# LayerNorm statistics moved to a token-per-partition layout, widened back through the TensorEngine, with a reordered sum-of-squares loop

A Trainium2 kernel in raw Bass, reviewed for correctness before it was run.

## The reference

~~~python
import math
import jax, jax.numpy as jnp
from jax import lax
import numpy as np
D_MODEL = 1024
BATCH = 1
SEQ = 512
DEPTH = 2
DEC_BATCH = 8
DEC_SEQ = 8
PAST_LEN = 4096
PAGE_SIZE = 128
D_FF = 2752
DN_ALPHA = (2 * DEPTH) ** 0.25
DN_BETA = (8 * DEPTH) ** -0.25
LN_EPS = 1e-5
POOL_WIDTH = D_MODEL // 2
POOL_GROUPS = 4
POOL_GW = POOL_WIDTH // POOL_GROUPS
POOL_WINDOWS = (2, 4, 8, 16)
POOL_STATE = max(POOL_WINDOWS) - 1
GMLP_WIDTH = D_MODEL // 2
GMLP_HEADS = 4
GMLP_HD = GMLP_WIDTH // GMLP_HEADS
GMLP_CHUNK = 128
NSA_HEADS = 16
NSA_KV = 4
NSA_HPG = NSA_HEADS // NSA_KV
NSA_HD = 64
CMP_LEN = 32
CMP_STRIDE = 16
CMP_HIDDEN = 128
SEL_BLOCK = 64
N_SEL = 16
WINDOW = 512
SEL_QBLK = 16
WIN_QBLK = 128
kernel_name = "pool_gmlp_nsa_macaron_deepnorm_step"
def layer_norm(x, g, b):
    xf = x.astype(jnp.float32)
    mu = jnp.mean(xf, -1, keepdims=True)
    var = jnp.mean(jnp.square(xf - mu), -1, keepdims=True)
    return ((xf - mu) * lax.rsqrt(var + LN_EPS) * g + b).astype(x.dtype)
def swiglu(x, w_in, w_out):
    gate, up = jnp.split(x @ w_in, 2, axis=-1)
    return (jax.nn.silu(gate) * up) @ w_out
def alibi_slopes(n_heads):
    return 2.0 ** (-8.0 * (jnp.arange(n_heads, dtype=jnp.float32) + 1.0) / n_heads)
def masked_softmax(s, mask):
    s = jnp.where(mask, s.astype(jnp.float32), -1e30)
    m = jnp.max(s, -1, keepdims=True)
    e = jnp.where(mask, jnp.exp(s - m), 0.0)
    return e / jnp.maximum(jnp.sum(e, -1, keepdims=True), 1e-30)
def pool_gmlp_mixer(h, pos0, pool_past, w_in, pool_w, pool_scale, gm_ln_g, gm_ln_b, gm_ws, gm_b, w_out):
    B, T, _ = h.shape
    z = h @ w_in
    p = z[..., :POOL_WIDTH]
    u = z[..., POOL_WIDTH:POOL_WIDTH + GMLP_WIDTH]
    v = layer_norm(z[..., POOL_WIDTH + GMLP_WIDTH:], gm_ln_g, gm_ln_b)
    ext = jnp.concatenate([pool_past.astype(p.dtype), p], axis=1)
    ext32 = ext.astype(jnp.float32)
    csum = jnp.pad(jnp.cumsum(ext32, axis=1), ((0, 0), (1, 0), (0, 0)))
    hi = csum[:, POOL_STATE + 1:]
    tpos = pos0 + jnp.arange(T)
    means = []
    for g, w in enumerate(POOL_WINDOWS):
        ch = slice(g * POOL_GW, (g + 1) * POOL_GW)
        lo = csum[:, POOL_STATE + 1 - w:POOL_STATE + 1 - w + T, ch]
        cnt = jnp.minimum(w, tpos + 1).astype(jnp.float32)[None, :, None]
        means.append((hi[..., ch] - lo) / cnt)
    d = (jnp.concatenate(means, -1) - ext32[:, POOL_STATE:]).astype(h.dtype)
    a = jnp.einsum('btgc,gcd->btgd', d.reshape(B, T, POOL_GROUPS, POOL_GW), pool_w).reshape(B, T, POOL_WIDTH) * pool_scale
    C = min(T, GMLP_CHUNK)
    nc = T // C
    causal = jnp.tril(jnp.ones((C, C), dtype=bool))
    ws = jnp.where(causal, gm_ws[:, :C, :C], 0)
    mix = jnp.einsum('hts,bcshd->bcthd', ws, v.reshape(B, nc, C, GMLP_HEADS, GMLP_HD)) + gm_b[:, :C].T[None, None, :, :, None]
    gb = u * mix.reshape(B, T, GMLP_WIDTH)
    y = jnp.concatenate([a, gb], axis=-1) @ w_out
    return y, ext[:, -POOL_STATE:], v
def compress_blocks(x, pe, w1, b1, w2):
    B, L = x.shape[:2]
    rc = CMP_LEN // CMP_STRIDE
    nch = -(-L // CMP_STRIDE)
    xc = jnp.pad(x, ((0, 0), (0, nch * CMP_STRIDE - L), (0, 0), (0, 0))).reshape(B, nch, CMP_STRIDE, NSA_KV, NSA_HD)
    pe = pe.reshape(rc, CMP_STRIDE, NSA_HD)
    w1 = w1.reshape(rc, CMP_STRIDE, NSA_HD, CMP_HIDDEN)
    nb = nch - rc + 1
    hid = b1
    for r in range(rc):
        hid = hid + jnp.einsum('bcpgd,pdf->bcgf', xc[:, r:r + nb] + pe[r][:, None, :], w1[r])
    return jax.nn.gelu(hid) @ w2
def selection_importance(pc, nsb):
    rs = SEL_BLOCK // CMP_STRIDE
    rc = CMP_LEN // CMP_STRIDE
    nb = pc.shape[-1]
    pp = jnp.pad(pc, [(0, 0)] * (pc.ndim - 1) + [(rc - 1, rs * nsb - nb)])
    imp = None
    for n in range(rc):
        seg = pp[..., rc - 1 - n:rc - 1 - n + rs * nsb]
        part = seg.reshape(seg.shape[:-1] + (nsb, rs)).sum(-1)
        imp = part if imp is None else imp + part
    return imp
def nsa_mixer(h, pos0, cmp_past, slc_past, win_past, w_in, cmp_pe, cmp_w1, cmp_b1, cmp_w2, w_out):
    B, T, _ = h.shape
    qw = NSA_HEADS * NSA_HD
    kvw = 3 * 2 * NSA_KV * NSA_HD
    z = h @ w_in
    q = z[..., :qw].reshape(B, T, NSA_KV, NSA_HPG, NSA_HD)
    kv = z[..., qw:qw + kvw].reshape(B, T, 3, 2, NSA_KV, NSA_HD)
    gates = jax.nn.sigmoid(z[..., qw + kvw:].astype(jnp.float32)).reshape(B, T, 3, NSA_KV, NSA_HPG)
    kv_cmp, kv_slc, kv_win = kv[:, :, 0], kv[:, :, 1], kv[:, :, 2]
    tpos = pos0 + jnp.arange(T)
    slopes = alibi_slopes(NSA_HEADS).reshape(NSA_KV, NSA_HPG)
    scale = NSA_HD ** -0.5
    full_cmp = kv_cmp if cmp_past is None else jnp.concatenate([cmp_past, kv_cmp], axis=1)
    L = full_cmp.shape[1]
    kc = compress_blocks(full_cmp[:, :, 0], cmp_pe[0], cmp_w1[0], cmp_b1[0], cmp_w2[0])
    vc = compress_blocks(full_cmp[:, :, 1], cmp_pe[1], cmp_w1[1], cmp_b1[1], cmp_w2[1])
    nb = kc.shape[1]
    cend = jnp.arange(nb) * CMP_STRIDE + CMP_LEN - 1
    dist_c = tpos[:, None] - cend[None, :]
    s_c = jnp.einsum('btghd,bngd->bghtn', q, kc).astype(jnp.float32) * scale - slopes[:, :, None, None] * dist_c
    p_cmp = masked_softmax(s_c, dist_c >= 0)
    o_cmp = jnp.einsum('bghtn,bngd->btghd', p_cmp.astype(vc.dtype), vc)
    full_slc = kv_slc if slc_past is None else jnp.concatenate([slc_past, kv_slc], axis=1)
    nsb = -(-L // SEL_BLOCK)
    imp = selection_importance(jnp.sum(p_cmp, axis=2), nsb)
    jblk = jnp.arange(nsb)[None, :]
    jt = (tpos // SEL_BLOCK)[:, None]
    forced = (jblk == 0) | (jblk == jt) | (jblk == jt - 1)
    score = jnp.where(forced, jnp.inf, jnp.where(jblk <= jt, imp, -jnp.inf))
    n_sel = min(N_SEL, nsb)
    _, idx = lax.top_k(score, n_sel)
    idx = idx.transpose(0, 2, 1, 3)
    kvb = jnp.pad(full_slc, ((0, 0), (0, nsb * SEL_BLOCK - L), (0, 0), (0, 0), (0, 0)))
    kvb = kvb.reshape(B, nsb, SEL_BLOCK, 2, NSA_KV, NSA_HD).transpose(0, 4, 1, 2, 3, 5)
    bi = jnp.arange(B)[:, None, None, None]
    gi = jnp.arange(NSA_KV)[None, None, :, None]
    qb = SEL_QBLK if T % SEL_QBLK == 0 else T
    nq = T // qb
    def sel_block(args):
        q_b, i_b, t_b = args
        g = kvb[bi, gi, i_b].reshape(B, qb, NSA_KV, n_sel * SEL_BLOCK, 2, NSA_HD)
        kpos = (i_b[..., None] * SEL_BLOCK + jnp.arange(SEL_BLOCK)).reshape(B, qb, NSA_KV, n_sel * SEL_BLOCK)
        dd = t_b[None, :, None, None] - kpos
        s = jnp.einsum('bqghd,bqgkd->bqghk', q_b, g[..., 0, :]).astype(jnp.float32) * scale - slopes[None, None, :, :, None] * dd[:, :, :, None, :]
        pr = masked_softmax(s, (dd >= 0)[:, :, :, None, :])
        return jnp.einsum('bqghk,bqgkd->bqghd', pr.astype(g.dtype), g[..., 1, :])
    def to_blocks(a, blk, n):
        return a.reshape((B, n, blk) + a.shape[2:]).swapaxes(0, 1)
    o_slc = lax.map(sel_block, (to_blocks(q, qb, nq), to_blocks(idx, qb, nq), tpos.reshape(nq, qb)))
    o_slc = o_slc.swapaxes(0, 1).reshape(B, T, NSA_KV, NSA_HPG, NSA_HD)
    if win_past is None:
        ext = jnp.pad(kv_win, ((0, 0), (WINDOW, 0), (0, 0), (0, 0), (0, 0)))
        new_win = kv_win[:, -min(WINDOW, T):]
    else:
        wb = win_past.shape[1]
        buf = jnp.concatenate([win_past, kv_win], axis=1)
        new_win = buf[:, -wb:]
        ext = jnp.pad(buf, ((0, 0), (WINDOW - wb, 0), (0, 0), (0, 0), (0, 0)))
    wq = WIN_QBLK if T % WIN_QBLK == 0 else T
    nw = T // wq
    def win_block(args):
        q_b, c = args
        kvs = lax.dynamic_slice_in_dim(ext, c * wq, WINDOW + wq, axis=1)
        kpos = pos0 - WINDOW + c * wq + jnp.arange(WINDOW + wq)
        tq = pos0 + c * wq + jnp.arange(wq)
        dd = tq[:, None] - kpos[None, :]
        mask = (dd >= 0) & (dd < WINDOW) & (kpos[None, :] >= 0)
        s = jnp.einsum('bqghd,bkgd->bghqk', q_b, kvs[:, :, 0]).astype(jnp.float32) * scale - slopes[:, :, None, None] * dd
        pr = masked_softmax(s, mask)
        return jnp.einsum('bghqk,bkgd->bqghd', pr.astype(kvs.dtype), kvs[:, :, 1])
    o_win = lax.map(win_block, (to_blocks(q, wq, nw), jnp.arange(nw)))
    o_win = o_win.swapaxes(0, 1).reshape(B, T, NSA_KV, NSA_HPG, NSA_HD)
    o = (gates[:, :, 0, :, :, None] * o_cmp + gates[:, :, 1, :, :, None] * o_slc + gates[:, :, 2, :, :, None] * o_win)
    y = o.reshape(B, T, NSA_HEADS * NSA_HD).astype(h.dtype) @ w_out
    return y, kv_cmp, kv_slc, new_win
def trunk(x, pos0, pool_past, cmp_past, slc_past, win_past, w_ffn_in, w_ffn_out, ln_g, ln_b,
          w_in_even, pool_w, pool_scale, gm_ln_g, gm_ln_b, gm_ws, gm_b, w_out_even,
          w_in_odd, cmp_pe, cmp_w1, cmp_b1, cmp_w2, w_out_odd):
    for layer in range(DEPTH):
        x = layer_norm(DN_ALPHA * x + 0.5 * swiglu(x, w_ffn_in[layer, 0], w_ffn_out[layer, 0]), ln_g[layer, 0], ln_b[layer, 0])
        if layer % 2 == 0:
            y, pool_state, gm_v = pool_gmlp_mixer(x, pos0, pool_past, w_in_even, pool_w, pool_scale,
                                                  gm_ln_g, gm_ln_b, gm_ws, gm_b, w_out_even)
        else:
            y, cmp_rows, slc_rows, win_buf = nsa_mixer(x, pos0, cmp_past, slc_past, win_past, w_in_odd,
                                                       cmp_pe, cmp_w1, cmp_b1, cmp_w2, w_out_odd)
        x = layer_norm(DN_ALPHA * x + y, ln_g[layer, 1], ln_b[layer, 1])
        x = layer_norm(DN_ALPHA * x + 0.5 * swiglu(x, w_ffn_in[layer, 1], w_ffn_out[layer, 1]), ln_g[layer, 2], ln_b[layer, 2])
    return x, pool_state, gm_v, cmp_rows, slc_rows, win_buf
def setup_inputs(seed: int = 0) -> dict:
    key = jax.random.key(seed)
    ks = jax.random.split(key, 24)
    n_pages = PAST_LEN // PAGE_SIZE
    n_used = DEC_BATCH * n_pages
    n_phys = n_used + n_used // 4
    wb = min(WINDOW, PAST_LEN)
    def nrm(k, shape, s):
        return jax.random.normal(k, shape, jnp.float32) * s
    kv_scale = jnp.array([1.0, DN_BETA], jnp.float32)
    x_prompt = nrm(ks[0], (BATCH, SEQ, D_MODEL), 1.0)
    x_sample = nrm(ks[1], (DEC_BATCH, DEC_SEQ, D_MODEL), 1.0)
    state_l0_pool = nrm(ks[2], (DEC_BATCH, POOL_STATE, POOL_WIDTH), 1.0)
    cache_l1_cmp_kv = nrm(ks[3], (n_phys, PAGE_SIZE, 2, NSA_KV, NSA_HD), 1.0) * kv_scale[:, None, None]
    cache_l1_slc_kv = nrm(ks[4], (n_phys, PAGE_SIZE, 2, NSA_KV, NSA_HD), 1.0) * kv_scale[:, None, None]
    cache_l1_win_kv = nrm(ks[5], (DEC_BATCH, wb, 2, NSA_KV, NSA_HD), 1.0) * kv_scale[:, None, None]
    page_table = jax.random.permutation(ks[6], n_phys)[:n_used].reshape(DEC_BATCH, n_pages).astype(jnp.int32)
    w_ffn_in = nrm(ks[7], (DEPTH, 2, D_MODEL, 2 * D_FF), D_MODEL ** -0.5)
    w_ffn_out = nrm(ks[8], (DEPTH, 2, D_FF, D_MODEL), D_FF ** -0.5 * DN_BETA)
    ln_g = 1.0 + nrm(ks[9], (DEPTH, 3, D_MODEL), 0.02)
    ln_b = nrm(ks[10], (DEPTH, 3, D_MODEL), 0.02)
    w_in_even = nrm(ks[11], (D_MODEL, POOL_WIDTH + 2 * GMLP_WIDTH), D_MODEL ** -0.5)
    pool_w = nrm(ks[12], (POOL_GROUPS, POOL_GW, POOL_GW), POOL_GW ** -0.5)
    pool_scale = 1.0 + nrm(ks[13], (POOL_WIDTH,), 0.1)
    gm_ln_g = 1.0 + nrm(ks[14], (GMLP_WIDTH,), 0.02)
    gm_ln_b = nrm(ks[15], (GMLP_WIDTH,), 0.02)
    gm_ws = nrm(ks[16], (GMLP_HEADS, GMLP_CHUNK, GMLP_CHUNK), GMLP_CHUNK ** -0.5)
    gm_b = 1.0 + nrm(ks[17], (GMLP_HEADS, GMLP_CHUNK), 0.1)
    w_out_even = nrm(ks[18], (POOL_WIDTH + GMLP_WIDTH, D_MODEL), (POOL_WIDTH + GMLP_WIDTH) ** -0.5 * DN_BETA)
    kq, kkv, kg = jax.random.split(ks[19], 3)
    wq = nrm(kq, (D_MODEL, NSA_HEADS * NSA_HD), D_MODEL ** -0.5)
    wkv = nrm(kkv, (D_MODEL, 3, 2, NSA_KV * NSA_HD), D_MODEL ** -0.5) * kv_scale[:, None]
    wg = nrm(kg, (D_MODEL, 3 * NSA_HEADS), D_MODEL ** -0.5)
    w_in_odd = jnp.concatenate([wq, wkv.reshape(D_MODEL, -1), wg], axis=1)
    cmp_pe = nrm(ks[20], (2, CMP_LEN, NSA_HD), 0.1)
    k1, k2 = jax.random.split(ks[21])
    cmp_w1 = nrm(k1, (2, CMP_LEN * NSA_HD, CMP_HIDDEN), (CMP_LEN * NSA_HD) ** -0.5)
    cmp_b1 = nrm(k2, (2, CMP_HIDDEN), 0.02)
    cmp_w2 = nrm(ks[22], (2, CMP_HIDDEN, NSA_HD), CMP_HIDDEN ** -0.5)
    w_out_odd = nrm(ks[23], (NSA_HEADS * NSA_HD, D_MODEL), (NSA_HEADS * NSA_HD) ** -0.5 * DN_BETA)
    return {"x_prompt": x_prompt, "x_sample": x_sample, "state_l0_pool": state_l0_pool,
            "cache_l1_cmp_kv": cache_l1_cmp_kv, "cache_l1_slc_kv": cache_l1_slc_kv,
            "cache_l1_win_kv": cache_l1_win_kv, "page_table": page_table,
            "w_ffn_in": w_ffn_in, "w_ffn_out": w_ffn_out, "ln_g": ln_g, "ln_b": ln_b,
            "w_in_even": w_in_even, "pool_w": pool_w, "pool_scale": pool_scale,
            "gm_ln_g": gm_ln_g, "gm_ln_b": gm_ln_b, "gm_ws": gm_ws, "gm_b": gm_b, "w_out_even": w_out_even,
            "w_in_odd": w_in_odd, "cmp_pe": cmp_pe, "cmp_w1": cmp_w1, "cmp_b1": cmp_b1, "cmp_w2": cmp_w2,
            "w_out_odd": w_out_odd}
def reference(x_prompt, x_sample, state_l0_pool, cache_l1_cmp_kv, cache_l1_slc_kv, cache_l1_win_kv, page_table,
              w_ffn_in, w_ffn_out, ln_g, ln_b, w_in_even, pool_w, pool_scale, gm_ln_g, gm_ln_b, gm_ws, gm_b,
              w_out_even, w_in_odd, cmp_pe, cmp_w1, cmp_b1, cmp_w2, w_out_odd):
    pool0 = jnp.zeros((x_prompt.shape[0], POOL_STATE, POOL_WIDTH), x_prompt.dtype)
    y_prompt, pool_p, _, cmp_p, slc_p, win_p = trunk(
        x_prompt, 0, pool0, None, None, None, w_ffn_in, w_ffn_out, ln_g, ln_b,
        w_in_even, pool_w, pool_scale, gm_ln_g, gm_ln_b, gm_ws, gm_b, w_out_even,
        w_in_odd, cmp_pe, cmp_w1, cmp_b1, cmp_w2, w_out_odd)
    db, n_pages = page_table.shape
    cmp_past = cache_l1_cmp_kv[page_table].reshape((db, n_pages * PAGE_SIZE) + cache_l1_cmp_kv.shape[2:])
    slc_past = cache_l1_slc_kv[page_table].reshape((db, n_pages * PAGE_SIZE) + cache_l1_slc_kv.shape[2:])
    y_sample, pool_s, gmv_s, cmp_s, slc_s, win_s = trunk(
        x_sample, n_pages * PAGE_SIZE, state_l0_pool, cmp_past, slc_past, cache_l1_win_kv,
        w_ffn_in, w_ffn_out, ln_g, ln_b,
        w_in_even, pool_w, pool_scale, gm_ln_g, gm_ln_b, gm_ws, gm_b, w_out_even,
        w_in_odd, cmp_pe, cmp_w1, cmp_b1, cmp_w2, w_out_odd)
    return (y_prompt, y_sample, pool_p, pool_s, gmv_s, cmp_p, slc_p, win_p, cmp_s, slc_s, win_s)
_drawn_inputs = setup_inputs
def setup_inputs(seed=0):
    import zlib
    import numpy as np
    out = dict(_drawn_inputs(seed))
    spreads = {}
    factors = {'pool_scale': 2.733,
     'gm_ln_g': 28.047,
     'gm_ln_b': 26.285,
     'cmp_pe': 6.198,
     'cmp_b1': 25.94,
     'gm_b': 3.058,
     'cache_l1_slc_kv': 2.679}
    for name, (base, spread) in spreads.items():
        noise = np.random.default_rng([zlib.crc32(name.encode()), seed]).standard_normal(out[name].shape)
        drawn = base * np.exp(spread * noise) if base else spread * noise
        out[name] = __import__('jax').numpy.asarray(drawn.astype(out[name].dtype))
    for name, factor in factors.items():
        out[name] = (out[name] * factor).astype(out[name].dtype)
    return out
~~~

## The kernel before

This version passed the check below.

Parts that the change does not touch are left out, as marked.

~~~python
from contextlib import ExitStack
import numpy as np
import concourse.bass as bass
from concourse import mybir
F32 = mybir.dt.float32
F32R = mybir.dt.float32r
I32 = mybir.dt.int32
ACT = mybir.ActivationFunctionType
ALU = mybir.AluOpType
AX = mybir.AxisListType
P = 128
DM = 1024
DK = DM // P
TP, DB, DT = 512, 8, 8
TS = DB * DT
T = TP + TS
TT = TP // P
TH = T // 2
TILES = [(i * P, P) for i in range(TT)] + [(TP, TS)]
FF = 2752
FT = -(-FF // P)
FL = FF - (FT - 1) * P
FH = FT // 2
FB = FH + DK
FW = FH * P
ALPHA = 4 ** 0.25
EPS = 1e-5
PW, NG = 512, 4
PAST = 15
EXT = PAST + TP + DB * (PAST + DT)
NH, KV, HPG, HD = 16, 4, 4, 64
HID = 128
PL = 4096
PAGE = 128
NPG = PL // PAGE
CS = 16
NCH = PL // CS
NB = NCH - 1
NBP = TP // CS - 1
NSB = PL // 64 + 1
WIN = 512
NEG = -1e30
STEPS = 41
RING = 4
RB = 2048
ROW = 2 * KV * HD
NLN = 6
ODD_SPLIT = 10
SP_BASE = [0, 2 * FB, 4 * FB, 6 * FB + ODD_SPLIT]
LN_OF = [0, 2, 3, 5]
MIX = [1, 4]
Y_BASE = [0, 16, 24, 40, 56, 64]
X_BASE = {1: 8, 2: 16, 3: 24, 4: 32}
def slope(head):
    return 2.0 ** (-8.0 * (head + 1) / NH)
def constants():
    parts = {}
    p = np.arange(P)[:, None]
    parts["ident"] = np.eye(P)
    parts["mean"] = np.full((P, P), 1.0 / DM)
    parts["tri"] = (p <= np.arange(P)[None, :]) * 1.0
    rep = np.zeros((P, TS))
    rep[:DT] = np.tile(np.eye(DT), (1, DB))
# ... lines 64 to 67 left out
    parts["rcnt"] = np.tile(np.concatenate([1.0 / np.minimum(w, np.arange(16) + 1) for w in (2, 4, 8, 16)])[None], (P, 1))
# ... lines 69 to 85 left out
    parts["spiece"] = np.tile(4.0 * np.arange(4)[None], (P, 2))
# ... lines 87 to 97 left out
    parts["uslope"] = np.tile(slope((u // 8 * 2 + u % 2) * 4 + u // 2 % 4)[None], (P, 1))
# ... lines 99 to 113 left out
def bass_hybrid_trunk_step(nc, a, consts, cdram, outs):
# ... lines 115 to 120 left out
    with ctx:
        at = [-(-nc.sbuf_base // 32) * 32]
        first_byte = {}
        def sb(name, shape, dt=F32, over=None, skip=0):
            size = 4 * int(np.prod(shape[1:]))
            if over is None:
# ... lines 127 to 131 left out
        def sem(name):
            return ctx.enter_context(nc.semaphore(name))
        CN = cdram.shape[1]
# ... lines 135 to 153 left out
        psum = ctx.enter_context(nc.psum_tensor("psum", [P, 4096], F32))
        ident = C("ident")
        def pair(z):
            return psum[:, z * 1024:z * 1024 + T]
        def halves(z):
            return psum[:, z * 1024:(z + 1) * 1024].rearrange("p (c n) -> p c n", c=2)[:, :, 0:TH]
        def hv(x):
            if len(x.shape) == 3:
                return x.rearrange("p o (c n) -> p (o c) n", c=2)
            return x.rearrange("p (c n) -> p c n", c=2)
        def bank(z, n=512):
            return psum[:, z * 512:z * 512 + n]
        ident_in = sem("ident_in")
        consts_in = sem("consts_in")
# ... lines 168 to 171 left out
        hi_ready = sem("hi_ready")
        lo_ready = sem("lo_ready")
        xt_psum = sem("xt_psum")
        xt_sb = sem("xt_sb")
        xt_first = sem("xt_first")
        silu_ready = sem("silu_ready")
        gu_free = sem("gu_free")
        h_ready = sem("h_ready")
        y_ready = sem("y_ready")
        y_sum = sem("y_sum")
        sq_ready = sem("sq_ready")
        sq_used = sem("sq_used")
        sums_ready = sem("sums_ready")
        stats_done = sem("stats_done")
        centred = sem("centred")
        mean_ready = sem("mean_ready")
        var_ready = sem("var_ready")
        std_ready = sem("std_ready")
        norm_ready = sem("norm_ready")
        x_full = sem("x_full")
        x_ready = sem("x_ready")
        dve_chain = sem("dve_chain")
        out_done = sem("out_done")
        gmv_out = sem("gmv_out")
        loc_in = sem("loc_in")
        z_ready = sem("z_ready")
        z_freeA = sem("z_freeA")
        z_freeD = sem("z_freeD")
        e_dif = sem("e_dif")
        v_var = sem("v_var")
        v_std = sem("v_std")
        blk_pos = {}
        nblk = 0
        for name, n in [("f0", 2 * FB), ("even", 10), ("f1", 2 * FB), ("f2", 2 * FB), ("odd", 15), ("f3", 2 * FB)]:
            blk_pos[name] = nblk
            nblk += n
        passed = sem("passed")
        def apart(eng):
            eng.sem_inc(passed, 1)
        def full_at(n):
            return 64 * (n // RING + 1)
        ext = big[:, 0:NG * EXT].rearrange("p (g n) -> p g n", g=NG)
        exs = ext[:, :, PAST + TP:].rearrange("p g (b s) -> p g b s", b=DB)
# ... lines 215 to 269 left out
        smask = w_["smask"].rearrange("p (h n) -> p h n", h=2)
        gre = w_["g2"].rearrange("p (u v g x) -> p u v g x", u=2, v=2, g=KV)
        pts = w_["pt"].rearrange("p (u n) -> p u n", u=2)
        kc = w_["kc"].rearrange("p (g n) -> p g n", g=2)
        l_ = cut(x_room[:, 4608:], [("w1c", 4096)])
        w1c = l_["w1c"].rearrange("p (v r k f) -> p v r k f", v=2, r=2, k=8)
        oc = w_["oc"].rearrange("p (a d) -> p a d", a=12)
        w2k = w_["w2k"].rearrange("p (g n) -> p g n", g=2)
        w2v = w_["w2v"]
        a_ = cut(act_tmp[:, :, :].rearrange("p s n -> p (s n)"),
                 [("pp", 264), ("ia", 65), ("ib", 65), ("madd", 65), ("m8", 16), ("kcb", P), ("peT", 32), ("b1", 2),
                  ("hb", 2), ("lp", 64), ("cm", 16), ("cl", 16), ("wts", 12), ("coef", 12), ("mx", 12), ("nb", 12),
                  ("ls", 12), ("tmp", 12), ("od", P)])
        kcb = a_["kcb"].rearrange("p (g n) -> p g n", g=2)
        s_ = cut(stat[:, :, :].rearrange("p i n -> p (i n)"), [("vcb", 512), ("ocs", 12 * HD), ("pst", 4 * 16)])
        vcb = s_["vcb"].rearrange("p (g n) -> p g n", g=2)
        ocs = s_["ocs"].rearrange("p (a d) -> p a d", a=12)
        ps_mx, ps_nb, ps_l, ps_cf = [s_["pst"][:, i * 16:(i + 1) * 16] for i in range(4)]
        extra = sb("extra", [P, RB])
        extra2 = sb("extra2", [P, RB])
        kst = [e[:, 0:5 * 256].rearrange("p (i n) -> p i n", i=5) for e in (extra, extra2)]
        cmp_slots = [ring[:, 0, :], extra[:, :]]
        slc_slots = [ring[:, 1, :], ring[:, 2, :], ring[:, 3, :], extra2[:, :]]
        idx = sb("idx", [P, 4, 2 * DB], I32)
        idx_cur = sb("idx_cur", [P, 4, 4], I32)[:, :, :]
        idx_first = sem("idx_first")
        idx_set = sem("idx_set")
        y_out = [sem("y_out0"), sem("y_out1")]
        y_tok = sem("y_tok")
        yt_psum = sem("yt_psum")
        ytok = big[:, 0:2 * DM].rearrange("p (i n) -> p i n", i=2)
        ptb = sb("ptb", [P, 2 * DB], I32)
        gscr = nc.dram_tensor("gate_rows", [DB, 48, DT], F32, kind="Internal").ap()
        n_in = sem("n_in")
        pt_in = sem("pt_in")
        idx_ready = sem("idx_ready")
        q_ready = sem("q_ready")
# ... lines 307 to 355 left out
        UNITS = units()
        NU = len(UNITS)
        AHEAD = NU // 2
        SU = 12
        WINC, CMPU, WINN, SLCN = range(4)
        COL = [1, 0] + list(range(2, SU))
        SEGS = [(3, SU), (1, 3)]
        CHUNK = {WINC: 0}
        CHUNK.update({4 + k: k + 1 for k in range(8)})
        R0 = 16 + 2 * TT
        SR = 32 + 18
# ... lines 367 to 371 left out
        def _(sp):
            def load_block(n, pieces):
# ... lines 374 to 381 left out
                for dst, src in pieces:
                    sp.dma_start(dst, src).then_inc(ring_full[n % RING], 64 // len(pieces))
            def kblock(w, c0, n, slot):
                return ring[:, slot, 0:DK * n].rearrange("p (k n) -> p k n", k=DK), \
                    w.rearrange("(k p) n -> p k n", p=P)[:, :, c0:c0 + n]
            def ffn_loads(l, i, f):
# ... lines 388 to 396 left out
                for h in range(2):
# ... lines 398 to 420 left out
                    for u in range(RING):
                        if f + h == 0 and u == 1:
                            sp.wait_ge(x_in, 16 * len(TILES))
                        w1_in(u, u)
                    for j in range(RING, FH):
# ... lines 426 to 485 left out
        def _(pool):
            def centre(ln):
                pool.wait_ge(mean_ready, ln + 1)
                for m in range(DK):
                    pool.tensor_tensor(yT[:, m, :], yT[:, m, :], stat[:, 0, :], ALU.subtract).then_inc(centred, 1)
            def low(F, u, slot, w):
                pool.wait_ge(hi_ready, F + 1)
                pool.tensor_tensor(w_sp[:, u % 2, 1, 0:w], ring[:, slot, 0:w], w_sp[:, u % 2, 0, 0:w].bitcast(F32),
                                   ALU.subtract).then_inc(lo_ready, 1)
            def ffn(f, ln=None):
                for h in range(2):
# ... lines 497 to 512 left out
            pool.dma_start(gms, gm_ws.rearrange("h t s -> t h s")).then_inc(loc_in, 16)
            pool.dma_start(gmb, gm_b.rearrange("(o h) t -> o h t", o=1).broadcast_to([P, NG, P])).then_inc(loc_in, 16)
            pool.dma_start(plw, pool_w.rearrange("g c d -> c g d")).then_inc(loc_in, 16)
            pool.dma_start(psc, pool_scale.rearrange("(g p) -> p g", p=P)).then_inc(loc_in, 16)
            pool.dma_start(lgg, gm_ln_g.rearrange("(o n) -> o n", o=1).broadcast_to([P, PW])).then_inc(loc_in, 16)
            pool.dma_start(lgb, gm_ln_b.rearrange("(o n) -> o n", o=1).broadcast_to([P, PW])).then_inc(loc_in, 16)
            pool.dma_start(past[0:DB * PAST, :], state_pool.rearrange("b s n -> (b s) n")).then_inc(loc_in, 16)
            pool.dma_start(pool_s[:, 0:PAST - DT, :], state_pool[:, DT:PAST, :]).then_inc(out_done, 16)
# ... lines 521 to 536 left out
            for g in range(16):
                if g == 8:
                    low_odd(3)
                pool.dma_start(ptb[g * 8:(g + 1) * 8, :], page_table.rearrange("(o b) (h g) -> g o (b h)", o=1, g=16)[g]
                               .broadcast_to([8, 2 * DB])).then_inc(pt_in, 16)
            low_odd(4)
            for g2 in range(2):
# ... lines 544 to 553 left out
            for c in range(6):
                r, v = c // 2, c % 2
                pool.wait_ge(kv_sb, c + 1)
                pool.dma_start(kv_dst[r][0][0].rearrange("(i p) k g d -> p i k (g d)", p=P)[:, :, v],
                               vtk[:, r - 1] if v and r else kst[c % 2][:, 0:TT]).then_inc(kv_out[c % 2], 16)
                pool.dma_start(kv_dst[r][1].rearrange("b t k g d -> b t k (g d)")[:, :, v],
                               kst[c % 2][TS:P, TT, :]).then_inc(kv_out[c % 2], 16)
                if 6 + c < ODD_SPLIT:
                    low_odd(6 + c)
# ... lines 563 to 571 left out
            for i in range(DB):
                pool.dma_start(gscr[i].rearrange("c t -> t c"), gates[i * DT:(i + 1) * DT, TT, :]).then_inc(g_scr, 16)
            pool.wait_ge(g_scr, 16 * DB)
            for r in range(3):
# ... lines 576 to 616 left out
        def _(act):
# ... lines 618 to 624 left out
            def high(f, U, full, done, slot, w=RB):
                act.wait_ge(ring_full[slot], full)
                if done is not None:
                    act.wait_ge(blk_done, done)
                act.activation(w_sp[:, U % 2, 0, 0:w], ring[:, slot, 0:w], ACT.Copy).then_inc(hi_ready, 1)
            def width(U):
                u = U % FB
# ... lines 632 to 642 left out
            for k in range(DK):
                act.wait_ge(xt_sb, k + 1)
                act.activation(x_hi[:, k, :], yT[:, k, :], ACT.Copy).then_inc(x_full, 1)
            high_at(0, 1)
            def ffn(f):
# ... lines 648 to 664 left out
                            high_at(f, FH + m + 2)
            def norm(ln, before=None, after=None):
                b = ln * DK
                y0 = Y_BASE[ln] + 2 + (DK if ln not in MIX else 0)
                def high_next(U):
                    if after == "odd":
                        high_odd(U)
                    else:
                        high_at(after, U)
                for m in range(DK):
                    if before is not None and m + 2 < DK:
                        high_at(before, FB + FH + m + 2)
                    act.wait_ge(y_sum, y0 + m + 1)
                    if m >= 3:
                        act.wait_ge(sq_used, ln * (DK - 1) + max(1, m - 3))
                    act.activation(tmp3[m % 3], yT[:, m, :], ACT.Square).then_inc(sq_ready, 1)
                if after is not None:
                    high_next(0)
                act.wait_ge(stats_done, 2 * ln + 1)
                act.activation(hv(stat[:, 0, :]), halves(0), ACT.Copy).then_inc(mean_ready, 1)
                act.wait_ge(var_ready, ln + 1)
                act.activation(stat[:, 2, :], stat[:, 1, :], ACT.Sqrt).then_inc(std_ready, 1)
                if after is not None:
                    high_next(1)
                if ln == 1:
                    act.wait_ge(out_done, 3 * 16)
                for m in range(DK):
                    act.wait_ge(norm_ready, b + m + 1)
                    g, c = lng[:, ln, m:m + 1], lnb[:, ln, m:m + 1]
                    if after is not None:
                        act.activation(x_hi[:, m, :], yT[:, m, :], ACT.Identity, bias=c, scale=g)
                    act.activation(yT[:, m, :], yT[:, m, :], ACT.Identity, bias=c, scale=g)\
                        .then_inc(x_ready if after is None else x_full, 1)
            ffn(0)
            act.wait_ge(consts_in, 16)
            act.wait_ge(ln_in, 32)
            norm(0, before=0)
            act.wait_ge(loc_in, 7 * 16)
            for h in range(NG):
                act.wait_ge(z_ready, 4 + h + 1)
                act.activation(hv(uT[:, h, :]), halves(h), ACT.Copy).then_inc(z_freeA, 1)
            for i, (t0, n) in enumerate(TILES):
                act.wait_ge(v_var, i + 1)
                act.activation(mv[0:n, i, 3:4], mv[0:n, i, 2:3], ACT.Sqrt).then_inc(v_std, 1)
            for g in range(NG):
                act.wait_ge(z_ready, 22 + g)
                act.activation(hv(cat[:, g, :]), halves((g + 1) % 4), ACT.Copy, scale=psc[:, g:g + 1]).then_inc(z_freeA, 1)
            norm(1, after=1)
            ffn(1)
# ... lines 714 to 716 left out
            for z in range(8):
                act.wait_ge(q_ready, z + 1)
                act.activation(hv(qT[:, z, :]), halves(z % 4), ACT.Copy, scale=C("qscale")[:, z:z + 1]).then_inc(q_free, 1)
                if z % 2 == 1:
                    high_odd(z // 2 + 2)
            for r in range(2):
                for i in range(2):
                    high_odd(6 + 2 * r + i)
                for gp in range(2):
                    z = 8 + 2 * r + gp
                    act.wait_ge(q_ready, z + 1)
                    act.activation(hv(kT[:, r, gp, :]), halves(3), ACT.Copy).then_inc(q_free, 1)
            act.wait_ge(q_ready, 13)
            act.activation(gates[:, 0:TT, :], bank(0, TT * 48).rearrange("p (i n) -> p i n", i=TT), ACT.Sigmoid)
            act.activation(gates[0:TS, TT, :], bank(0)[0:TS, TT * 48:(TT + 1) * 48], ACT.Sigmoid).then_inc(q_free, 1)
            def t_round(n, dst, src):
                act.wait_ge(t_ready, n + 1)
                act.activation(dst, src, ACT.Copy).then_inc(t_act, 1)
            def xtc_round(base, kt, v, half, width, bk=0):
                t_round(base, xTc[:, kt, v, :, half * P:half * P + width],
# ... lines 737 to 744 left out
            def pt_copy(n, u, rows, w):
                act.wait_ge(ptp_ready, n + 1)
                if not isinstance(rows, int):
                    act.activation(pts[0:rows[0], u, 0:P], bank(4 + u)[0:rows[0], 0:P], ACT.Copy)
                    act.activation(pts[0:rows[1], u, P:2 * P], bank(4 + u)[0:rows[1], P:2 * P], ACT.Copy).then_inc(pt_sb, 1)
                else:
                    act.activation(pts[0:rows, u, 0:w], bank(4 + u)[0:rows, 0:w], ACT.Copy).then_inc(pt_sb, 1)
            act.wait_ge(n_in, 9 * 16)
            act.wait_ge(hb_ready, 1)
# ... lines 754 to 771 left out
            def regroup_values(b, o, q, half):
                act.wait_ge(cmp_full[half], b * 64 + (o * 64 + 16 * (q + 1)))
                act.wait_ge(gre_free, b * 8 + (o * 8 + 4 + 2 * q + half + 1))
                act.activation(gre[:, half, 1].rearrange("c g (p d) -> c g p d", p=4),
                               cmp_slots[half].rearrange("c (p v g d) -> c v g p d", p=4, v=2, g=KV)[:, 1],
                               ACT.Copy).then_inc(cmp_freeA, 1)
            prompt_exp(0)
            pt_copy(0, 0, P, 512)
# ... lines 780 to 860 left out
        def _(dve):
# ... lines 862 to 866 left out
            for k in range(DK):
                dve.wait_ge(xt_psum, k + 1)
                dve.tensor_copy(yT[:, k, :], pair(k % 4)).then_inc(xt_sb, 1)
            dve.wait_ge(xt_sb, DK)
            for k in range(DK):
                dve.wait_ge(x_full, k + 1)
                dve.tensor_tensor(x_lo[:, k, :], yT[:, k, :], x_hi[:, k, :].bitcast(F32), ALU.subtract).then_inc(xt_first, 1)
            def add(scale, m, sem_, count):
                dve.wait_ge(sem_, count)
                y = hv(yT[:, m, :]) if isinstance(m, int) else hv(yT[:, bass.ds(m[0], 1), :])
                slot = m % 2 if isinstance(m, int) else m[1] % 2
                dve.scalar_tensor_tensor(y, y, scale, halves(2 + slot), ALU.mult, ALU.add).then_inc(y_sum, 1)
            def last_sums(ln, scale, sem_, count):
                y0 = Y_BASE[ln] + 2 + (DK if ln not in MIX else 0)
                def squares(m):
                    dve.wait_ge(sq_ready, ln * DK + m + 1)
                    first = act_tmp[:, 0, :] if m == 1 else stat[:, 1, :]
                    if m > 1:
                        dve.wait_ge(sq_used, ln * (DK - 1) + m - 1)
                    dve.tensor_tensor(stat[:, 1, :], first, tmp3[m % 3], ALU.add).then_inc(sq_used, 1)
                for m in range(DK):
                    add(scale, m, sem_, count + m + 1)
                    dve.wait_ge(y_sum, y0 + m + 1)
                    if m > 0:
                        first = yT[:, 0, :] if m == 1 else stat[:, 0, :]
                        step(dve.tensor_tensor(stat[:, 0, :], first, yT[:, m, :], ALU.add))
                    if m == DK - 1:
                        dve.sem_inc(sums_ready, 1)
                    if m > 1:
                        squares(m - 1)
                squares(DK - 1)
                dve.wait_ge(sq_used, (ln + 1) * (DK - 1))
                dve.sem_inc(sums_ready, 1)
            def ffn(f):
                for h in range(2):
                    c = f * FT + h * FH
                    n0 = blk_pos[f"f{f}"] + h * FB
                    def hidden(j, s, n=P):
                        dve.wait_ge(silu_ready, j + (c + 1))
                        gate = act_tmp[0:n, s, :].rearrange("p (c n) -> p c n", c=2)
                        up = halves(2 * s + (1 if n == P else 0))[0:n]
                        hh = hv(h_hi[0:n, bass.ds(j, 1), :])
                        dve.tensor_tensor(hh, gate, up, ALU.mult)
                        dve.wait_ge(h_ready, j + (c + 1))
                        dve.tensor_tensor(hv(tmp3[2][0:n]), gate, up, ALU.mult)\
                            .then_inc(gu_free, 1)
                        dve.wait_ge(gu_free, j + (c + 3))
                        dve.tensor_tensor(h_lo[0:n, bass.ds(j, 1), :], tmp3[2][0:n].rearrange("p (o n) -> p o n", o=1),
                                          h_hi[0:n, bass.ds(j, 1), :].bitcast(F32), ALU.subtract).then_inc(h_ready, 1)
                    with dve.Fori(0, FH // 2) as i:
                        for u in range(2):
                            hidden(i * 2 + u, u)
                    hidden(FH - 1, (FH - 1) % 2, P if h == 0 else FL)
                    if h == 0:
                        with dve.Fori(0, DK // 2) as i:
                            for u in range(2):
                                add(2 * ALPHA, (i * 2 + u, u), blk_done, i * 2 + (n0 + FH + u + 1))
                    else:
                        last_sums(LN_OF[f], 1.0, blk_done, n0 + FH)
            def norm(ln, eps):
                b = ln * DK
                def low(m):
                    dve.wait_ge(x_full, X_BASE[ln] + m + 1)
                    dve.tensor_tensor(x_lo[:, m, :], yT[:, m, :], x_hi[:, m, :].bitcast(F32), ALU.subtract)\
                        .then_inc(x_ready, 1)
                dve.wait_ge(mean_ready, ln + 1)
                step(dve.tensor_tensor(stat[:, 2, :], stat[:, 0, :], stat[:, 0, :], ALU.mult))
                dve.wait_ge(stats_done, 2 * ln + 2)
                step(dve.tensor_tensor(hv(stat[:, 1, :]), halves(1), hv(stat[:, 2, :]), ALU.subtract))
                dve.tensor_scalar(stat[:, 1, :], stat[:, 1, :], 0.0, eps, ALU.max, ALU.add).then_inc(var_ready, 1)
                dve.wait_ge(std_ready, ln + 1)
                step(dve.reciprocal(stat[:, 2, :], stat[:, 2, :]))
                for m in range(DK):
                    dve.wait_ge(centred, b + m + 1)
                    dve.tensor_tensor(yT[:, m, :], yT[:, m, :], stat[:, 2, :], ALU.mult).then_inc(norm_ready, 1)
                    if ln in X_BASE and m > 0:
                        low(m - 1)
                if ln in X_BASE:
                    low(DK - 1)
            ffn(0)
            norm(0, 4 * EPS)
            dve.wait_ge(consts_in, 16)
            dve.wait_ge(loc_in, 7 * 16)
            step(dve.memset(ext[:, :, 0:PAST], 0.0))
            for g in range(NG):
                dve.wait_ge(z_ready, g + 1)
                step(dve.tensor_copy(ext[:, g, PAST:PAST + TP], psum[:, g * 1024:g * 1024 + TP]))
                step(dve.tensor_copy(pnew[:, g, :], psum[:, g * 1024 + TP:g * 1024 + T]))
                dve.tensor_copy(exs[:, g, :, PAST:], psum[:, g * 1024 + TP:g * 1024 + T]
                                .rearrange("p (b t) -> p b t", b=DB)).then_inc(z_freeD, 1)
            dve.wait_ge(z_ready, 9)
            dve.tensor_tensor(wsT, bank(0).rearrange("p (h t) -> p h t", h=NG),
                              C("tri").rearrange("p (o t) -> p o t", o=1).broadcast_to([P, NG, P]),
                              ALU.mult).then_inc(z_freeD, 1)
            dve.wait_ge(z_ready, 10)
            for g in range(NG):
# ... lines 963 to 966 left out
            dve.tensor_tensor(wsB[0:TS], bank(4, NG * TS)[0:TS].rearrange("p (h t) -> p h t", h=NG),
                              C("bdiag")[0:TS].rearrange("p (o t) -> p o t", o=1).broadcast_to([TS, NG, TS]),
                              ALU.mult).then_inc(z_freeD, 1)
            dve.wait_ge(z_ready, 12)
            dve.tensor_copy(prow_p[0:PAST, :], bank(6)[0:PAST])
            dve.tensor_copy(prow_s[0:TS, :], bank(7)[0:TS]).then_inc(z_freeD, 1)
            def pooling(g):
# ... lines 974 to 985 left out
                dve.scalar_tensor_tensor(
                    d[:, TP:T].rearrange("p (b t) -> p b t", b=DB),
                    src[:, PAST + TP:].rearrange("p (b s) -> p b s", b=DB)[:, :, PAST:], 0.5 ** (g + 1),
                    exs[:, g, :, PAST:], ALU.mult, ALU.subtract).then_inc(e_dif, 1)
                dve.wait_ge(e_dif, g + 1)
            for i, (t0, n) in enumerate(TILES):
# ... lines 992 to 994 left out
                step(dve.bn_aggr(mv[0:n, i, 0:2], bns[0:n, i, :]))
                dve.tensor_scalar(mv[0:n, i, 2:3], mv[0:n, i, 1:2], EPS, None, ALU.add).then_inc(v_var, 1)
                dve.wait_ge(v_std, i + 1)
                step(dve.reciprocal(mv[0:n, i, 3:4], mv[0:n, i, 3:4]))
                step(dve.tensor_scalar(vtok[0:n, i, :], src, mv[0:n, i, 0:1], mv[0:n, i, 3:4],
                                       ALU.subtract, ALU.mult))
                step(dve.tensor_tensor(vtok[0:n, i, :], vtok[0:n, i, :], lgg[0:n], ALU.mult))
                dve.tensor_tensor(vtok[0:n, i, :], vtok[0:n, i, :], lgb[0:n], ALU.add).then_inc(z_freeD, 1)
                if i < NG:
                    dve.wait_ge(z_freeD, 9 + i)
                    pooling(i)
            dve.wait_ge(z_freeA, NG)
            for h in range(NG):
# ... lines 1008 to 1013 left out
                step(dve.tensor_tensor(cs.rearrange("p (b t) -> p b t", b=DB), ps.rearrange("p (b t) -> p b t", b=DB),
                                       gmb[:, h:h + 1, 0:DT].broadcast_to([P, DB, DT]), ALU.add))
                dve.tensor_tensor(cat[:, NG + h, :], cat[:, NG + h, :], uT[:, h, :], ALU.mult).then_inc(z_freeD, 1)
            last_sums(1, ALPHA, y_ready, 0)
            dve.wait_ge(out_done, 3 * 16)
# ... lines 1019 to 1028 left out
            for c in range(6):
# ... lines 1030 to 1035 left out
                dve.tensor_copy(vtk[:, r - 1] if v and r else kst[c % 2][:, 0:TT], src)
                dve.tensor_copy(kst[c % 2][TS:P, TT, :], bank(o0 + 2)[TS:P, 0:256]).then_inc(kv_sb, 1)
            def t_round(n, dst, src):
                dve.wait_ge(t_ready, n + 1)
                return dve.tensor_copy(dst, src).then_inc(t_dve, 1)
            def xtc_round(base, kt, v, half, width, bk=1):
                t_round(base, xTc[:, kt, v, :, half * P:half * P + width],
# ... lines 1043 to 1071 left out
            def prompt_soft(n):
# ... lines 1073 to 1076 left out
                S = sp3[:, n % 3, :]
                if kind == "cmp":
# ... lines 1079 to 1084 left out
                    step(dve.tensor_tensor(S3, S3, bc(a_["cm"]), ALU.subtract))
                    dve.tensor_tensor(S3, S3, bc(C("uslope")), ALU.mult).then_inc(soft, 1)
                    return
                c = n % 16
# ... lines 1089 to 1091 left out
                dve.tensor_scalar(ps_nb[:, c:c + 1], ps_mx[:, c:c + 1], -slope((2 * gp + g2) * HPG + h), None,
                                  ALU.mult).then_inc(soft, 1)
            def prompt_cmp_scale(n):
                kind, i, r, gp, h, g2 = UNITS[n]
# ... lines 1096 to 1102 left out
            def prompt_out(n):
                kind, i, r, gp, h, g2 = UNITS[n]
                O = otok[:, i % 2, :]
# ... lines 1106 to 1120 left out
                dve.scalar_tensor_tensor(O[:, u * HD:(u + 1) * HD], bank(6 + n % 2, HD), ps_cf[:, c:c + 1],
                                         O[:, u * HD:(u + 1) * HD], ALU.mult, ALU.add).then_inc(o_done, 1)
            def regroup_keys(b, o, q, half):
                dve.wait_ge(cmp_full[half], b * 64 + (o * 64 + 16 * (q + 1)))
# ... lines 1125 to 1157 left out
            def attend(b, last):
# ... lines 1159 to 1166 left out
                def soft_unit(a):
                    dve.wait_ge(sc_ready, ub + (NU + a + 1))
                    S = sp3[:, a % 3, :]
# ... lines 1170 to 1175 left out
                    step(dve.tensor_tensor_reduce(out=S[:, 0:w], in0=src[:, 0:w], in1=m[:, 0:w], scale=1.0,
                                                  scalar=-3e38, op0=ALU.add, op1=ALU.max, accum_out=mx))
                    dve.tensor_tensor(a_["nb"][:, a:a + 1], mx, nsl, ALU.mult).then_inc(soft, 1)
                def out_unit(a):
                    dve.wait_ge(o_ready, ub + (NU + a + 1))
# ... lines 1181 to 1223 left out
                S = sp3[:, CMPU % 3, 0:NB]
                dve.tensor_scalar(S, S, a_["tmp"][:, 0:1], None, ALU.mult).then_inc(p_norm, 1)
                for a in range(SU):
                    if a + 2 < SU and a != 2:
# ... lines 1228 to 1241 left out
            def merge(b):
                dve.wait_ge(o_done, b * SU + (NU + SU))
                step(dve.tensor_tensor(a_["mx"][:, 4:12], a_["mx"][:, 4:12], C("spiece"), ALU.add))
                for j, (a0, a1) in enumerate(SEGS):
                    step(dve.tensor_reduce(seg[:, j:j + 1], a_["mx"][:, a0:a1], AX.X, ALU.max))
                dve.tensor_tensor(seg[:, 2:4], seg[:, 0:2], nsl.broadcast_to([P, 2]), ALU.mult).then_inc(w_ready, 1)
                dve.wait_ge(w_exp, b + 1)
                step(dve.tensor_tensor(tmp[:, 1:12], a_["wts"][:, 1:12], a_["ls"][:, 1:12], ALU.mult))
# ... lines 1250 to 1284 left out
            norm(5, 4 * EPS)
            for i, (t0, n) in enumerate(TILES):
                dve.wait_ge(yt_psum, i + 1)
                if i >= 2:
                    dve.wait_ge(y_out[i % 2], 16 * (i // 2))
                dve.tensor_copy(ytok[0:n, i % 2, :], psum[0:n, (i % 4) * 1024:(i % 4 + 1) * 1024]).then_inc(y_tok, 1)
        @block.tensor
        def _(pe):
            def wide(out, lhsT, rhs, start, stop):
                m = lhsT.shape[-1]
                pe.matmul(out[0:m, 0:TP], lhsT, rhs[:, 0:TP], start=start, stop=stop)
                return pe.matmul(out[0:m, TP:T], lhsT, rhs[:, TP:T], start=start, stop=stop)
            def split(out, lhsT, rhs, start, stop):
                for c in range(2):
                    last = pe.matmul(out[:, c], lhsT, rhs[:, c * TH:(c + 1) * TH], start=start, stop=stop)
                return last
            def split3(out, hi, lo, rhs_hi, rhs_lo, start, stop):
                split(out, hi, rhs_hi, start, False)
                split(out, hi, rhs_lo, False, False)
                return split(out, lo, rhs_hi, False, stop)
            def norm_sums(ln):
                pe.wait_ge(consts_in, 16)
                pe.wait_ge(sums_ready, 2 * ln + 1)
                split(halves(0), C("mean"), stat[:, 0, :], True, True).then_inc(stats_done, 1)
                pe.wait_ge(sums_ready, 2 * ln + 2)
                split(halves(1), C("mean"), stat[:, 1, :], True, True).then_inc(stats_done, 1)
            def ffn(f, ln):
                for h in range(2):
                    F0 = SP_BASE[f] + h * FB
                    u0 = h * FB
                    c0 = f * FT + h * FH
                    y0 = Y_BASE[ln] + 2 + h * DK
                    def gate_up(j, u, first=False):
                        pe.wait_ge(lo_ready, j + (F0 + 1))
                        if not isinstance(j, int) or j >= 2 or h + f > 0:
                            pe.wait_ge(gu_free, j + (c0 + 1))
                        if h == 1 and u > 0:
                            pe.wait_ge(y_sum, y0)
                        hi, lo = [w_sp[:, (u0 + u) % 2, d, :].rearrange("p (k c n) -> p k c n", k=DK, c=2)
                                  for d in range(2)]
                        s = u % 2
                        for k, c in [(k, c) for k in range(DK) for c in range(2)] if first else \
                                [(k, c) for c in range(2) for k in range(DK)]:
                            if first and c == 0:
                                pe.wait_ge(x_ready if ln > 0 else xt_first, DK * max(ln - 1, 0) + k + 1)
                            last = split3(halves(2 * s + c), hi[:, k, c, :], lo[:, k, c, :], x_hi[:, k, :], x_lo[:, k, :],
                                          k == 0, k == DK - 1)
                        last.then_inc(blk_done, 1)
# ... lines 1333 to 1382 left out
            pe.wait_ge(ident_in, 16)
            pe.wait_ge(x_in, 16 * len(TILES))
            for k in range(DK):
                if k >= 4:
# ... lines 1387 to 1445 left out
            for h in range(NG):
# ... lines 1447 to 1451 left out
                pe.matmul(psum[:, s * 1024 + TP:s * 1024 + T], vtok[0:TS, TT, h * P:(h + 1) * P],
                          wsB[0:TS, h, :], start=True, stop=True).then_inc(z_ready, 1)
            for g in range(NG):
                pe.wait_ge(z_freeD, 14 + g)
                pe.wait_ge(e_dif, g + 1)
                split(halves((g + 1) % 4), plw[:, g, :], dif[:, g, :], True, True).then_inc(z_ready, 1)
            pe.wait_ge(z_freeD, 17)
            pe.wait_ge(z_freeA, 8)
# ... lines 1460 to 1524 left out
            def t_round(n, even, tiles, free=0):
                pe.wait_ge(t_act if even else t_dve, n - free)
                for out, src in tiles:
                    last = pe.transpose(out, src, ident[0:src.shape[0], 0:src.shape[0]])
                return last.then_inc(t_ready, 1)
            def xtc_round(n, even, slot, v, kt, rows, bk=None, free=0):
                bk = bank((0 if even else 1) if bk is None else bk)
# ... lines 1532 to 1663 left out
            def output_transpose(b):
                pe.wait_ge(od_ready, b + 1)
                pe.wait_ge(o_done, b * SU + (NU + SU))
                pe.transpose(bank(6, P), a_["od"], ident).then_inc(ot_ready, 1)
            def keys(b, o, a):
                c = CHUNK[a]
# ... lines 1670 to 1773 left out
_INS = ["x_prompt", "x_sample", "state_l0_pool", "cache_l1_cmp_kv", "cache_l1_slc_kv", "cache_l1_win_kv", "page_table",
        "w_ffn_in", "w_ffn_out", "ln_g", "ln_b", "w_in_even", "pool_w", "pool_scale", "gm_ln_g", "gm_ln_b", "gm_ws",
        "gm_b", "w_out_even", "w_in_odd", "cmp_pe", "cmp_w1", "cmp_b1", "cmp_w2", "w_out_odd"]
_OUTS = [(1, TP, DM), (DB, DT, DM), (1, PAST, PW), (DB, PAST, PW), (DB, DT, PW),
         (1, TP, 2, KV, HD), (1, TP, 2, KV, HD), (1, WIN, 2, KV, HD),
         (DB, DT, 2, KV, HD), (DB, DT, 2, KV, HD), (DB, WIN, 2, KV, HD)]
def kernel(**inputs):
# ... lines 1781 to 1784 left out
    for name in _INS:
        a = np.ascontiguousarray(inputs[name])
        arrays[f"in_{name}"] = a
        args.append(nc.dram_tensor(f"in_{name}", a.shape, mybir.dt.from_np(a.dtype), kind="ExternalInput").ap())
    where, table = constants()
    arrays["shape_tables"] = table
    tables = nc.dram_tensor("shape_tables", table.shape, F32, kind="ExternalInput").ap()
    outs = [nc.dram_tensor(f"out_{i}", shape, F32, kind="ExternalOutput").ap() for i, shape in enumerate(_OUTS)]
# ... lines 1793 to 1796 left out
~~~

## The change

The mean, variance, square root and reciprocal of each LayerNorm were computed on [128, 576] tiles in which every partition held the same numbers. This version has the TensorEngine put each token's sums on its own partition, so those steps run on the [128, 5] rows of a tile called `tok`. It then spreads the mean and reciprocal deviation back over all partitions with matmuls against the identity. In `last_sums`, each square is now added before the next output block is picked up.

~~~diff
--- before.py
+++ after.py
@@ -39,8 +39,10 @@
 NBP = TP // CS - 1
 NSB = PL // 64 + 1
 WIN = 512
 NEG = -1e30
+TOK0 = [min(i * P, T - P) for i in range(TT + 1)]
+NT = len(TOK0)
 STEPS = 41
 RING = 4
 RB = 2048
 ROW = 2 * KV * HD
@@ -186,8 +188,12 @@
         centred = sem("centred")
         mean_ready = sem("mean_ready")
         var_ready = sem("var_ready")
         std_ready = sem("std_ready")
+        mean_wide = sem("mean_wide")
+        rstd_wide = sem("rstd_wide")
+        tok_mean = sem("tok_mean")
+        tok_rstd = sem("tok_rstd")
         norm_ready = sem("norm_ready")
         x_full = sem("x_full")
         x_ready = sem("x_ready")
         dve_chain = sem("dve_chain")
@@ -284,8 +290,9 @@
         s_ = cut(stat[:, :, :].rearrange("p i n -> p (i n)"), [("vcb", 512), ("ocs", 12 * HD), ("pst", 4 * 16)])
         vcb = s_["vcb"].rearrange("p (g n) -> p g n", g=2)
         ocs = s_["ocs"].rearrange("p (a d) -> p a d", a=12)
         ps_mx, ps_nb, ps_l, ps_cf = [s_["pst"][:, i * 16:(i + 1) * 16] for i in range(4)]
+        tok = sb("tok", [P, 3, NT])
         extra = sb("extra", [P, RB])
         extra2 = sb("extra2", [P, RB])
         kst = [e[:, 0:5 * 256].rearrange("p (i n) -> p i n", i=5) for e in (extra, extra2)]
         cmp_slots = [ring[:, 0, :], extra[:, :]]
@@ -679,12 +686,12 @@
                         act.wait_ge(sq_used, ln * (DK - 1) + max(1, m - 3))
                     act.activation(tmp3[m % 3], yT[:, m, :], ACT.Square).then_inc(sq_ready, 1)
                 if after is not None:
                     high_next(0)
-                act.wait_ge(stats_done, 2 * ln + 1)
-                act.activation(hv(stat[:, 0, :]), halves(0), ACT.Copy).then_inc(mean_ready, 1)
+                act.wait_ge(mean_wide, ln + 1)
+                act.activation(stat[:, 0, :], pair(0), ACT.Copy).then_inc(mean_ready, 1)
                 act.wait_ge(var_ready, ln + 1)
-                act.activation(stat[:, 2, :], stat[:, 1, :], ACT.Sqrt).then_inc(std_ready, 1)
+                act.activation(tok[:, 2, :], tok[:, 2, :], ACT.Sqrt).then_inc(std_ready, 1)
                 if after is not None:
                     high_next(1)
                 if ln == 1:
                     act.wait_ge(out_done, 3 * 16)
@@ -884,17 +891,17 @@
                     if m > 1:
                         dve.wait_ge(sq_used, ln * (DK - 1) + m - 1)
                     dve.tensor_tensor(stat[:, 1, :], first, tmp3[m % 3], ALU.add).then_inc(sq_used, 1)
                 for m in range(DK):
+                    if m > 1:
+                        squares(m - 1)
                     add(scale, m, sem_, count + m + 1)
                     dve.wait_ge(y_sum, y0 + m + 1)
                     if m > 0:
                         first = yT[:, 0, :] if m == 1 else stat[:, 0, :]
                         step(dve.tensor_tensor(stat[:, 0, :], first, yT[:, m, :], ALU.add))
                     if m == DK - 1:
                         dve.sem_inc(sums_ready, 1)
-                    if m > 1:
-                        squares(m - 1)
                 squares(DK - 1)
                 dve.wait_ge(sq_used, (ln + 1) * (DK - 1))
                 dve.sem_inc(sums_ready, 1)
             def ffn(f):
@@ -928,18 +935,21 @@
                 def low(m):
                     dve.wait_ge(x_full, X_BASE[ln] + m + 1)
                     dve.tensor_tensor(x_lo[:, m, :], yT[:, m, :], x_hi[:, m, :].bitcast(F32), ALU.subtract)\
                         .then_inc(x_ready, 1)
-                dve.wait_ge(mean_ready, ln + 1)
-                step(dve.tensor_tensor(stat[:, 2, :], stat[:, 0, :], stat[:, 0, :], ALU.mult))
+                dve.wait_ge(stats_done, 2 * ln + 1)
+                dve.tensor_copy(tok[:, 0, :], bank(0, NT)).then_inc(tok_mean, 1)
+                dve.wait_ge(tok_mean, ln + 1)
+                step(dve.tensor_tensor(tok[:, 1, :], tok[:, 0, :], tok[:, 0, :], ALU.mult))
                 dve.wait_ge(stats_done, 2 * ln + 2)
-                step(dve.tensor_tensor(hv(stat[:, 1, :]), halves(1), hv(stat[:, 2, :]), ALU.subtract))
-                dve.tensor_scalar(stat[:, 1, :], stat[:, 1, :], 0.0, eps, ALU.max, ALU.add).then_inc(var_ready, 1)
+                step(dve.tensor_tensor(tok[:, 2, :], bank(2, NT), tok[:, 1, :], ALU.subtract))
+                dve.tensor_scalar(tok[:, 2, :], tok[:, 2, :], 0.0, eps, ALU.max, ALU.add).then_inc(var_ready, 1)
                 dve.wait_ge(std_ready, ln + 1)
-                step(dve.reciprocal(stat[:, 2, :], stat[:, 2, :]))
+                dve.reciprocal(tok[:, 1, :], tok[:, 2, :]).then_inc(tok_rstd, 1)
+                dve.wait_ge(rstd_wide, ln + 1)
                 for m in range(DK):
                     dve.wait_ge(centred, b + m + 1)
-                    dve.tensor_tensor(yT[:, m, :], yT[:, m, :], stat[:, 2, :], ALU.mult).then_inc(norm_ready, 1)
+                    dve.tensor_tensor(yT[:, m, :], yT[:, m, :], pair(2), ALU.mult).then_inc(norm_ready, 1)
                     if ln in X_BASE and m > 0:
                         low(m - 1)
                 if ln in X_BASE:
                     low(DK - 1)
@@ -1302,13 +1312,27 @@
                 split(out, hi, rhs_hi, start, False)
                 split(out, hi, rhs_lo, False, False)
                 return split(out, lo, rhs_hi, False, stop)
             def norm_sums(ln):
+                def per_token(out, sums):
+                    for i, t0 in enumerate(TOK0):
+                        last = pe.matmul(out[:, i:i + 1], sums[:, t0:t0 + P], C("mean")[:, 0:1], start=True, stop=True)
+                    last.then_inc(stats_done, 1)
+                def widened(out, col):
+                    for i, t0 in enumerate(TOK0):
+                        skip = i * P - t0
+                        last = pe.matmul(out[:, i * P:min((i + 1) * P, T)], col[:, i:i + 1].broadcast_to([P, P]),
+                                         ident[:, skip:], start=True, stop=True)
+                    return last
                 pe.wait_ge(consts_in, 16)
                 pe.wait_ge(sums_ready, 2 * ln + 1)
-                split(halves(0), C("mean"), stat[:, 0, :], True, True).then_inc(stats_done, 1)
+                per_token(bank(0), stat[:, 0, :])
                 pe.wait_ge(sums_ready, 2 * ln + 2)
-                split(halves(1), C("mean"), stat[:, 1, :], True, True).then_inc(stats_done, 1)
+                per_token(bank(2), stat[:, 1, :])
+                pe.wait_ge(tok_mean, ln + 1)
+                widened(pair(0), tok[:, 0, :]).then_inc(mean_wide, 1)
+                pe.wait_ge(tok_rstd, ln + 1)
+                widened(pair(2), tok[:, 1, :]).then_inc(rstd_wide, 1)
             def ffn(f, ln):
                 for h in range(2):
                     F0 = SP_BASE[f] + h * FB
                     u0 = h * FB
~~~

## The check

The check is the build for the chip, then a run in the instruction-level simulator with its race detector on. The run must end, and the outputs must be finite and agree with the reference within bounds. The ways it can end:

A. it passes
B. a data race: two accesses to the same memory (SBUF, PSUM or DRAM) that nothing orders, a PSUM bank conflict among them
C. a semaphore race: a wait that different increments can meet, or an increment or clear that is not ordered with a wait and can change what the wait sees
D. deadlock or hang: instructions wait on each other for ever, whether the build finds the cycle, the simulator stops, or the run times out
E. NaN or inf turns up in an output or on the way
F. wrong values: finite, but they differ from the reference by more than the check allows
G. a read of memory that was never written or still holds another tile's data, or an access out of bounds
H. the build refuses the kernel: no space, an operand or instruction that the hardware rules do not allow, or a check of the builder such as low-precision accumulation
I. the chip stops the program with an error

## The review, before the run

**Layout and indices.** `TOK0` is [0, 128, 256, 384, 448] and `NT` is 5, so the last tile overlaps the fourth and covers tokens 448 to 575. `per_token` computes `sums[:, t0:t0+P].T @ C("mean")[:, 0:1]`. This gives the mean over 1024 channels per token and writes all 128 rows of columns 0 to 4. In `widened`, out[m, n] is `tok[n + skip, i]`. For i=4, `skip` is 64, the output is columns 512:576, and `ident[:, 64:]` has 64 columns, so token 512+n arrives at column 512+n. No output crosses a bank: four 128-column pieces fill the first bank and 64 columns go to the second.

**PSUM bits.** Several `start=True` matmuls share a bank on disjoint columns. The Trainium skill's PSUM page says such a start clears written-bits, not data. Nothing accumulates here, so earlier columns survive.

**Banks.**
- `bank(0)` is bank 0 and `bank(2)` is bank 2. `pair(0)` is banks 0 and 1; `pair(2)` is banks 4 and 5, the same banks as `halves(2)`.
- Bank 0 is read by DVE before `tok_mean`, and PE waits `tok_mean` before overwriting it.
- DVE reads bank 2 while PE or ACT may be on banks 0 and 1, which is disjoint.
- PE writes banks 4 and 5 only after `tok_rstd`. DVE raises that after its last `add`, whose completion it awaited through `y_sum`. Earlier ACT readers are ordered through `sq_ready`.

**Reuse of banks 4 and 5.** This deserves the least trust, because DVE now reads `pair(2)` during all eight multiplies. In the FFN, the first `gate_up` writes `halves(0)` and `halves(1)` and waits `x_ready` for all eight k before block 1 touches `halves(2)`. The eighth `x_ready` follows the eighth `norm_ready`, so this is safe. After norms 0, 3 and 5 the next PE code is not shown. It is safe if one 256-column block, or one token tile, is finished first. The visible `halves(z % 4)`, `z_ready` and `yt_psum` numbering suggests that. A k-major loop over four outputs would race.

**`tok` hazards.**
- Row 0: the next norm's write follows the earlier PE read through `rstd_wide`.
- Row 1: the square is stepped before the subtract reads it, and the subtract is stepped before `reciprocal` overwrites it. PE's read of the reciprocal is closed by `rstd_wide`.
- Row 2: the chain is DVE, `var_ready`, in-place ACT sqrt, `std_ready`, DVE.

**`stat` hazards.** ACT overwrites `stat[:, 0, :]` after `mean_wide`, later than PE's read of the sums. Pool's reads end in `centred`, which DVE waits. PE's read of `stat[:, 1, :]` is closed by `stats_done` at 2*ln+2.

**Counts.** Each norm adds two to `stats_done` and one each to `mean_wide`, `rstd_wide`, `tok_mean` and `tok_rstd`. The waits are 2*ln+1, 2*ln+2 and ln+1, for ln 0 to 5.

**Deadlock.** PE's new waits need DVE, then ACT's sqrt, then DVE. ACT's `high_next(0)` needs earlier blocks that PE has already completed, and `high_next(1)` comes after `std_ready`.

In `last_sums`, `squares(m-1)` needs ACT's square m-1, which needs `add(m-1)` and at most PE's y-block m-1. Neither needs `add(m)`. ACT's buffer wait of `max(1, m-3)` is met: square 3 needs `squares(1)`, issued at m=2. The counts of `sq_used` and `sums_ready` do not change.

**Operands.** Each DVE instruction has at most one PSUM input. `broadcast_to` on a [P, 1] slice already appears in `merge`; here it is an fp32 stationary operand with step 0, which no shown rule forbids. PE waits for both `ident_in` and `consts_in`.

**Space.** `tok` holds 60 bytes per partition, and four semaphores are added. SBUF is well filled and the allocator is not shown, so a small doubt remains.

**Numerics.** The formula is the same E[y²] − mean², with clamp and eps. Multiplication by identity copies values, and every `tok` entry is finite and written.

Chances: A 81%, B 7%, C 1%, D 2%, E 1%, F 2%, G 1%, H 4%, I 1%.

Forecast: A

## The result

The version passed the check. It also gave the right result on a Trainium2 chip.

## Which parts matter

Each of these was run through the same check:

- the change without its part at lines 932 to 1310 (from `dve.wait_ge(mean_ready, ln + 1)`) of the kernel before: deadlocked ("DeadlockException: Deadlock detected! / simulate(): machine quiescent with 60 timeline(s) still parked — deadlock: /   core 0 I-1182: parked on SemWait { wait: SyncWait { sync_type: semaphore, id: 124, ant_name: Some("mean_ready"), wait_mode: sem_ge_imm, wait_value: Some(1), wait_reg: None }, receive_overhead_ns: 35 }")

## Why

The change replaces one handshake among three engines, and it holds because all three sides moved together. In the new code DVE waits `stats_done`, copies `bank(0, NT)` and raises `tok_mean`. PE waits `tok_mean`, spreads the mean and raises `mean_wide`. ACT waits `mean_wide`, copies `pair(0)` to `stat[:, 0, :]` and raises `mean_ready` for Pool. DVE no longer waits `mean_ready`; it goes on to the variance.

The run with a part left out shows that the parts depend on each other. That part covers both the DVE norm and PE's `norm_sums`. The ACT side stays new, so `act.wait_ge(mean_wide, ln + 1)` stands ahead of ACT's `mean_ready` increment in program order. The only increment of `mean_wide`, on PE, is gone. The old DVE norm opens with `dve.wait_ge(mean_ready, ln + 1)`, and Pool's `centre` waits for the same value, so both wait for ACT, which waits for nothing that will come. The tool message names a wait for `mean_ready` at value 1, which is the first norm; it does not name the engine. ACT's place in the chain is read from the code.

**Bank 0.** PE writes five columns there, DVE reads them, and PE then overwrites the bank with the spread mean. `pe.wait_ge(tok_mean, ln + 1)` orders the read before the overwrite. Without that line PE would write the bank, and read `tok[:, 0, :]`, with nothing ordering it after the DVE copy (not run).

**Banks 4 and 5.** `pair(2)` and `halves(2)` are the same banks. `last_sums` reads `halves(2 + slot)`, and the spread reciprocal is written later. `pe.wait_ge(tok_rstd, ln + 1)` places that write after the reciprocal, which follows every `add` in DVE's order; `dve.wait_ge(y_sum, y0 + m + 1)` awaits each add's completion. On the far side DVE reads `pair(2)` in all eight multiplies. Where an FFN follows, the first `gate_up` (taken to be called with `first=True`; the calls are left out) writes `halves(0)` and `halves(1)` and waits `x_ready` once for each k, before the second one writes `halves(2)`. The eighth `x_ready` follows the eighth multiply.

**The overlapping last tile.** `TOK0` ends in 448, and `skip = i * P - t0` is 64 there. `ident[:, skip:]` has 64 columns and picks rows 64 to 127 of the tile, tokens 512 to 575. With `ident[:, 0:64]` instead, the 64 sample tokens would get the statistics of tokens 448 to 511: finite wrong values (not run).

**The `tok` rows.** Row 1 holds the squared mean and then the reciprocal. The subtract that reads the square goes through `step`, and PE's read of the reciprocal ends before `rstd_wide`, which DVE awaits before the next norm. Row 0 is closed in the same way.

**The moved `squares`.** `squares(m - 1)` now precedes `add(m)`. It needs ACT's square m-1, which follows `add(m - 1)` through `y_sum`. No count of `sq_used` or `sums_ready` changes.

The evidence does not settle what each other part contributes, since only one reduced version is shown. The PE code after norms 0, 3 and 5 is left out above; for it the pass itself is the evidence. Nothing shown says whether the change is faster.

## On a chip

The result states that this version also gave the right values on a Trainium2 chip, so correctness there rests on that statement and not only on the simulator. The Trainium skill's PSUM page says a bank collision on the chip lets the run finish with an error status and wrong data, so a correct result supports the bank ordering without proving it for every timing. No chip timing is shown.

## The review in hindsight

The forecast was right. The deciding step was to treat `pair(2)` and `halves(2)` as the same banks and to follow both ends of their reuse: `tok_rstd` before PE's write, and the eighth `x_ready` after DVE's last read. The review also counted `stats_done`, `mean_wide`, `rstd_wide`, `tok_mean` and `tok_rstd` and followed PE's new waits through DVE, ACT's square root and DVE again. The reduced version stopped in that handshake, with `mean_wide`, one of the counted semaphores, left without an increment.

The open point was the PE code after norms 0, 3 and 5. Those lines are left out, so a remaining chance for a race was fair. No real flaw shows in the steps that carried the forecast.

## What to carry to other kernels

When a change reroutes a result through another engine, list each new semaphore with all its increments and all its waits, and check that every engine's part is present; the run with the DVE and PE parts left out deadlocked because the ACT wait had lost its only increment. When a PSUM region becomes a working operand, translate every alias into bank numbers, and check that the write into it comes after every earlier access of those banks and that the next access by another engine comes after its last read. The Trainium skill's PSUM page gives the reason: colliding accesses on one bank are not arbitrated by the chip.
